# A change to a kernel

A Trainium2 kernel in raw Bass. Each change is traced through the code before it is run; then its result is given, and at the end why.

## The inputs

From the reference program:

~~~python
D_MODEL = 1024
BATCH = 1
SEQ = 256
DEPTH = 2
GRID_W = 64
CTX_LEN = 256
HEAD_DIM = 64
BLK = 128
WINDOW = 128
ROPE_THETA = 10000.0
EPS = 1e-6
NEG = -1e30
N_HEADS_A = 8
N_KV_A = 2
GROUP_A = N_HEADS_A // N_KV_A
N_HEADS_B = 8
N_KV_B = 2
GROUP_B = N_HEADS_B // N_KV_B
QA_W = N_HEADS_A * HEAD_DIM
KVA_W = N_KV_A * HEAD_DIM
QB_W = N_HEADS_B * HEAD_DIM
KVB_W = N_KV_B * HEAD_DIM
IN_AB = QA_W + 2 * KVA_W + QB_W + 2 * KVB_W
AB_SPLITS = (QA_W, QA_W + KVA_W, QA_W + 2 * KVA_W, QA_W + 2 * KVA_W + QB_W, QA_W + 2 * KVA_W + QB_W + KVB_W)
MIX_AB = QA_W + QB_W
N_HEADS_C = 8
DV_C = 2 * HEAD_DIM
IN_C = 3 * N_HEADS_C * DV_C
MIX_C = N_HEADS_C * DV_C
N_GROUPS = 4
EXPERTS_PER_GROUP = 8
N_EXPERTS = N_GROUPS * EXPERTS_PER_GROUP
TOP_K = 2
D_EXPERT = 512
N_EVEN = (DEPTH + 1) // 2
N_ODD = DEPTH // 2
NSA_HEADS = 8
NSA_KV_GROUPS = 2
NSA_HEAD_DIM = 64
NSA_BRANCHES = 3
CMP_BLOCK = 32
CMP_STRIDE = 16
CMP_HIDDEN = 256
SEL_BLOCK = 64
N_SELECT = 16
N_LOCAL = 2
MLA_HEADS = 8
def setup_inputs(seed=0):
    out = dict(first_inputs(seed))
    for name, value in second_inputs(seed + 1).items():
        if name != "x":
            out[name + "_2"] = value
    return out
def setup_inputs(seed=0):
    import zlib
    import numpy as np
    out = dict(_drawn_inputs(seed))
    spreads = {}
    factors = {'norm_mix': 3.235,
     'qn_a': 8.0,
     'kn_a': 8.0,
     'sink_a': 8.0,
     'qn_b': 8.0,
     'kn_b': 8.0,
     'qn_c': 6.568,
     'kn_c': 6.87,
     'lam_c': 2.722,
     'b_group': 5.61,
     'b_expert': 8.0,
     'cmp_pos_k_2': 7.8,
     'mla_q_norm_2': 8.0,
     'mla_kv_norm_2': 3.194,
     'nsa_out_norm_2': 4.353,
     'mla_out_norm_2': 4.192,
     'mlp_norm_2': 2.843}
    for name, (base, spread) in spreads.items():
        noise = np.random.default_rng([zlib.crc32(name.encode()), seed]).standard_normal(out[name].shape)
        drawn = base * np.exp(spread * noise) if base else spread * noise
        out[name] = __import__('jax').numpy.asarray(drawn.astype(out[name].dtype))
    for name, factor in factors.items():
        out[name] = (out[name] * factor).astype(out[name].dtype)
    return out
~~~

## The kernel

This version passes the check below. Parts that the changes do not touch are left out, as marked.

~~~python
from contextlib import ExitStack, contextmanager
import numpy as np
import concourse.bass as bass
from concourse import mybir
P = 128
D = 1024
KB = D // P
DEPTH = 2
SEQ = 256
CTX = 256
TOK = SEQ + CTX
HD = 64
NEG = -1e30
EPS = 1e-6
GROUPS, PER_GROUP, EXPERTS = 4, 8, 32
ROUTES = GROUPS + EXPERTS
SLOTS = 64
# ... lines 18 to 43 left out
    at, out = 0, {}
    for name, width in spec:
# ... lines 46 to 79 left out
class Slots:
    def __init__(self):
        self.places, self.at, self.count, self.user = EARLY_PLACES, 0, 0, {}
    def resize(self, size):
        self.places, self.at = list(range(size)), 0
    def take(self):
        slot = self.places[self.at % len(self.places)]
        before = self.user.get(slot)
# ... lines 88 to 92 left out
    def __init__(self, sem, unit=1):
        self.sem, self.unit, self.n, self.laps = sem, unit, 0, []
    def value(self, back=0):
        value = (self.n - back) * self.unit
        if not self.laps:
            return max(value, 0)
        for i, per in self.laps:
            if per:
                value = value + i * (per * self.unit)
        return value
    def next(self, more=1):
        self.n += more
        return self.value()
# ... lines 106 to 117 left out
def build(nc, t):
# ... lines 119 to 123 left out
    with ctx:
        def sb(name, shape, dt=f32):
            return ctx.enter_context(nc.sbuf_tensor(name, shape, dt))
        def sem(name):
            return ctx.enter_context(nc.semaphore(name))
        par, con = sb("par", [P, par_w]), sb("con", [P, con_w])
        ring = sb("ring", [P, RING, CHUNK])
        X = sb("X", [P, 4, D])
        hT = sb("hT", [P, KB, TOK])
        gate = sb("gate", [P, 2, 2, D])
        rows = sb("rows", [P, 4, D])
        arena = sb("arena", [P, 18432])
        psum = ctx.enter_context(nc.psum_tensor("psum", [P, 8, 512], f32))
        def pa(name, at=0, width=None):
            o, w = par_at[name]
            return par[:, o + at:o + at + (width or w - at)]
        def co(name, at=0, width=None):
            o, w = con_at[name]
            return con[:, o + at:o + at + (width or w - at)]
        ident = co("ident")
        cpad = sb("cpad", [P, KB, 32])
        modT = [sb(f"modT{l}", [P, 48, 2]) for l in range(DEPTH)]
# ... lines 146 to 152 left out
        gain = sb("gain", [P, 2, KB, 2])
# ... lines 154 to 177 left out
        R = [rows[:, 0, 0:512], rows[:, 0, 512:1024]]
# ... lines 179 to 186 left out
        pick = arena[:, 10240:11264].rearrange("p (b t n) -> p b t n", b=2, t=4)
        share = arena[:, 11264:12288].rearrange("p (b t n) -> p b t n", b=2, t=4)
# ... lines 189 to 192 left out
        ySlot = arena[:, 14336:15360]
# ... lines 194 to 199 stand in the diff
        qT2 = arena[:, 3584:4608].rearrange("p (h n) -> p h n", h=4)
# ... lines 201 to 237 left out
        mm_v, v_free = sem("mm_v"), sem("v_free")
        mm_a, a_free = sem("mm_a"), sem("a_free")
        v_step, a_step, p_step = sem("v_step"), sem("a_step"), sem("p_step")
        c_ready, mod_row = sem("c_ready"), sem("mod_row")
        x_tile = sem("x_tile")
        x_ready, ss_ready, rs_done, xn_ready, gain_ready = (sem(n) for n in ("x_ready", "ss_ready", "rs_done", "xn_ready", "gain_ready"))
        hs_ready, hs_done, rows_ready = sem("hs_ready"), sem("hs_done"), sem("rows_ready")
        att_s, att_m, att_e, att_t, att_tv, att_ta, att_pv, att_o = (
            sem(n) for n in ("att_s", "att_m", "att_e", "att_t", "att_tv", "att_ta", "att_pv", "att_o"))
        ab_scored, ab_biased, ab_exp, ab_inverse, ab_spread, ab_copied, ab_turned, ab_tv, ab_ta, ab_pv, ab_out = (
            sem("ab_" + n) for n in ("scored", "biased", "exp", "inverse", "spread", "copied", "turned", "tv", "ta", "pv", "out"))
        c_scored, c_biased, c_exp, c_mixed, c_turned, c_ta, c_pv, c_out = (
            sem("c_" + n) for n in ("scored", "biased", "exp", "mixed", "turned", "ta", "pv", "out"))
        routed, exp_ready, chosen, pick_ready, sil_ready = (
            sem(n) for n in ("routed", "exp_ready", "chosen", "pick_ready", "sil_ready"))
        final_in, c_in = sem("final_in"), sem("c_in")
        cleared, blanked, x_zeroed, x_placed, x_scattered, x_turned = (sem(n) for n in ("cleared", "blanked", "x_zeroed", "x_placed", "x_scattered", "x_turned"))
        x_fetched = [sem(f"x_fetched{b}") for b in range(2)]
        gate_columns, gate_turned, gate_taken, gate_stored, gate_in = (
            sem("gate_" + n) for n in ("columns", "turned", "taken", "stored", "in"))
        kv_turned = sem("kv_turned")
        o_turned, o_taken, mix_ready, mix_done = (sem(n) for n in ("o_turned", "o_taken", "mix_ready", "mix_done"))
        rounds_ready = sem("rounds_ready")
        late = [{n: sem(f"late_{n}{l}") for n in ("loaded", "free", "product", "v", "a", "step", "round", "added")} for l in range(2)]
# ... lines 262 to 327 left out
        def width(g):
# ... lines 329 to 333 left out
        def _(pool):
# ... lines 335 to 344 left out
            def rsqrt_rows(nt):
                pool.wait_ge(ss_ready, ss.next())
                rsqrt(rstd[:, 0, 0:nt], sumsq[:, 0, 0:nt], D).then_inc(rs_done, 1)
            def rsqrt_half(r):
                pool.wait_ge(ss_ready, ss.next())
                rsqrt(rstd[:, 0, 2 * r:2 * r + 2], sumsq[:, 0, 2 * r:2 * r + 2], D).then_inc(rs_done, 1)
# ... lines 351 to 365 left out
            def clear(nt):
                pool.memset(shareT[:, 0:nt, :], 0.0)
                pool.memset(ySlot, 0.0)
                pool.memset(facc[:, 0:nt, :], 0.0).then_inc(cleared, 1)
            def dispatch():
                pool.wait_ge(x_zeroed, 16)
                pool.wait_ge(x_placed, 1)
                for m in range(4):
                    for j in range(2):
                        at = bass.IndirectOffsetOnAxis(ap=x_index[:, 2 * m + j:2 * m + j + 1], axis=0)
                        pool.indirect_dma_start(x_rows, at, hrow[:, m, :], None).then_inc(x_scattered, 16)
            rsqrt_rows(4)
# ... lines 378 to 384 stand in the diff
            rsqrt_heads(2 * 2 + 2 * 4, HD)
# ... lines 386 to 388 left out
            rsqrt_rows(2)
            for l in range(DEPTH):
                rsqrt_rows(2)
# ... lines 392 to 400 left out
        def _(act):
# ... lines 402 to 405 left out
            exps_in, routing = Tally(att_m), Tally(routed)
# ... lines 407 to 409 left out
            def so_far(sem):
                return own.setdefault(sem.name, Tally(sem)).next()
# ... lines 412 to 415 left out
            def squares(tiles):
                for m, tile in enumerate(tiles):
                    act.wait_ge(x_tile, tile_in.next())
                    inst = act.activation(rows[:, m, :], X[:, tile, :], ACT.Square, accum_out=sumsq[:, 0, m:m + 1])
                inst.then_inc(ss_ready, 1)
                act.wait_ge(ss_ready, so_far(ss_ready))
            def square(tile, last):
                act.wait_ge(x_tile, tile_in.next())
                inst = act.activation(rows[:, tile, :], X[:, tile, :], ACT.Square, accum_out=sumsq[:, 0, tile:tile + 1])
# ... lines 425 to 438 stand in the diff
                for m in range(2):
                    act.wait_ge(x_tile, tile_in.next())
                    act.activation(arena[:, D * m:D * m + D], X[:, 2 + m, :], ACT.Square, accum_out=sumsq[:, 0, m:m + 1]).then_inc(ss_ready, 1)
                    act.wait_ge(ss_ready, so_far(ss_ready))
            def start():
                act.wait_ge(c_in, 16)
                act.wait_ge(zeroed, 1)
                act.activation(cpad[:, :, 0:2], pa("c").rearrange("p (k r) -> p k r", r=2), ACT.Silu).then_inc(c_ready, 1)
# ... lines 447 to 456 left out
            def norm(n, which, tiles):
                act.wait_ge(gain_ready, n + 1)
                for r in (1, 0)[2 - len(tiles) // 2:]:
                    cols = slice(SEQ * (len(tiles) // 2 - 1 - r), SEQ * (len(tiles) // 2 - r))
                    for k in (2, 6):
                        act.wait_ge(mm_a, jobs.next())
                        bank = next_bank()
                        for j in range(2):
                            inst = act.activation(hT[:, k + j, cols], bank[:, SEQ * j:SEQ * j + SEQ], ACT.Identity,
                                                  bias=modT[n // 2][:, 24 * which + k + j, r:r + 1], scale=gain[:, which, k + j, r:r + 1])
                        inst.then_inc(a_free, 1)
                        act.wait_ge(a_free, so_far(a_free))
# ... lines 469 to 542 left out
            def heads_ab():
                for j in range(12):
# ... lines 545 to 549 left out
                    inst = act.activation(qT[:, q0:q0 + nq, cols], bank[:, 0:P * nq].rearrange("p (h n) -> p h n", h=nq), ACT.Copy)
                    if b["k"]:
                        g0 = b["k"][1]
                        inst = act.activation(kD[:, g0:g0 + 2, cols], bank[:, 256:512].rearrange("p (g n) -> p g n", g=2), ACT.Copy)
                    inst.then_inc(a_free, 1)
                    act.wait_ge(a_free, so_far(a_free))
            def heads_c():
# ... lines 557 to 563 stand in the diff
                            cols = slice(P * (tile - 2), P * (tile - 2) + P)
                            act.activation(qC[:, 4 * c:4 * c + 4, cols], bank, ACT.Copy).then_inc(a_free, 1)
                            act.wait_ge(a_free, so_far(a_free))
                        else:
                            act.activation(kT[:, 4 * c - 8:4 * c - 4, P * tile:P * tile + P], bank, ACT.Copy).then_inc(a_free, 1)
                            act.wait_ge(a_free, so_far(a_free))
            def attention(groups):
                def exps(g):
# ... lines 572 to 576 left out
                    for u in range(heads):
                        at = score_at(g, u)
                        inst = act.activation(probs[:, b % 2, nk * u:nk * u + nk], s[:, at:at + nk], ACT.Exp,
                                              bias=nbias[:, b, u:u + 1], scale=g["scale"], accum_out=psums[:, b, u:u + 1])
# ... lines 581 to 593 left out
            def attention_ab():
                def exps(n):
# ... lines 596 to 601 left out
                    for u in range(heads):
                        inst = act.activation(probs_ab[b][:, nk * u:nk * u + nk], s[:, nk * u:nk * u + nk], ACT.Exp,
                                              bias=nbias[:, b, u:u + 1], accum_out=psums[:, b, u:u + 1])
# ... lines 605 to 626 left out
            def attention_c():
                def exps(n):
                    b = n % 4
                    act.wait_ge(c_biased, n + 1)
                    for u in range(2):
                        inst = act.activation(probs_c[b][:, 512 * u:512 * u + 512], psum[:, 2 * (n % 2) + u, :], ACT.Exp,
                                              bias=nbias[:, b, u:u + 1], accum_out=psums[:, b, u:u + 1])
# ... lines 634 to 648 left out
            def lam_exp():
                act.wait_ge(routed, routing.next())
                act.activation(lam[:, 2:4], lam[:, 0:2], ACT.Exp).then_inc(exp_ready, 1)
                act.wait_ge(exp_ready, so_far(exp_ready))
            def outputs_T(nt, gains=None):
                for k in range(1, KB, 2):
                    act.wait_ge(mm_a, jobs.next())
                    bank = next_bank()
                    scale = 1.0 if gains is None else gains[:, 0:1]
                    act.activation(hT[:, k, 0:P * nt], bank[:, 0:P * nt], ACT.Copy, scale=scale).then_inc(a_free, 1)
# ... lines 659 to 666 stand in the diff
                                          bias=route[:, 2, tile, 0:1], accum_out=route[:, 2, tile, 1:2])
                inst.then_inc(exp_ready, 1)
                act.wait_ge(exp_ready, so_far(exp_ready))
                for tile in range(nt):
                    for h in range(2):
                        act.wait_ge(mm_a, jobs.next())
                        bank = next_bank()
# ... lines 674 to 682 stand in the diff
                        act.activation(xgT[:, b, 4 * h:4 * h + 4, :], psum[:, 5 + h, :].rearrange("p (k n) -> p k n", k=4),
                                  ACT.Copy).then_inc(a_free, 1)
# ... lines 685 to 723 left out
            norm(0, 0, [0, 1, 2, 3])
# ... lines 725 to 729 left out
            moe(0)
# ... lines 731 to 737 stand in the diff
            attention_c()
# ... lines 739 to 752 left out
        def _(dve):
# ... lines 754 to 759 left out
            def so_far(sem):
                return own.setdefault(sem.name, Tally(sem)).next()
# ... lines 762 to 800 left out
            def with_bias(l, c, bank):
                bias = pa("b_mod", at=6 * KB * l, width=6 * KB)[:, 4 * c:4 * c + 4, None].to_broadcast([P, 4, 2])
# ... lines 803 to 821 left out
            def scaled_rows(nt):
                dve.wait_ge(rs_done, norms_done.next())
                for m in range(nt):
                    dve.tensor_scalar(xn[:, m, :], X[:, 4 - nt + m, :], rstd[:, 0, m:m + 1], None, ALU.mult).then_inc(xn_ready, 1)
                    dve.wait_ge(xn_ready, so_far(xn_ready))
            def norm(n, which, tiles):
                dve.wait_ge(gain_ready, n + 1)
                for r in (1, 0)[2 - len(tiles) // 2:]:
                    cols = slice(SEQ * (len(tiles) // 2 - 1 - r), SEQ * (len(tiles) // 2 - r))
                    for k in (0, 4):
                        dve.wait_ge(mm_v, jobs.next())
                        bank = next_bank()
                        for j in range(2):
                            inst = dve.tensor_scalar(hT[:, k + j, cols], bank[:, SEQ * j:SEQ * j + SEQ], gain[:, which, k + j, r:r + 1],
                                                     modT[n // 2][:, 24 * which + k + j, r:r + 1], ALU.mult, ALU.add)
                        inst.then_inc(v_free, 1)
                        dve.wait_ge(v_free, so_far(v_free))
            def scaled_half(r):
                dve.wait_ge(rs_done, norms_done.next())
# ... lines 841 to 853 stand in the diff
                return ap.rearrange("p (h n) -> p h n", n=n)
# ... lines 855 to 883 left out
            def heads_ab():
                for j in range(12):
# ... lines 886 to 897 left out
                    if tile >= 2:
                        tab = slice(HD * (tile - 2), HD * (tile - 2) + HD)
# ... lines 900 to 920 left out
            def heads_c():
                j = 0
# ... lines 923 to 929 stand in the diff
                            dve.wait_ge(used, chunks.next(2))
                        else:
                            dve.wait_ge(mm_v, jobs.next())
# ... lines 933 to 938 left out
                        if tile >= 2:
                            tab = slice(HD * (tile - 2), HD * (tile - 2) + HD)
# ... lines 941 to 971 left out
                        dve.tensor_scalar(nbias[:, b, 0:heads], mx[:, b, 0:heads], -g["scale"], None, ALU.mult).then_inc(att_m, 1)
# ... lines 973 to 975 left out
                        dve.scalar_tensor_tensor(nbias[:, b, 0:heads], mx[:, b, 0:heads], -g["scale"], nsink[:, h:h + heads], ALU.mult, ALU.min).then_inc(v_step, 1)
# ... lines 977 to 1031 left out
            def attention_ab():
                def maxima(n):
# ... lines 1034 to 1049 left out
                    top, bias = (x[:, b, 0:heads].rearrange("p (s t) -> p s t", s=2) for x in (mx, nbias))
# ... lines 1051 to 1129 left out
            def rms_rows(heads, scratch):
# ... lines 1131 to 1138 left out
                for tile in range(2):
                    dve.wait_ge(hs_done, heads_done.next())
                    scale = rstd[:, at[tile], 0:heads, None].to_broadcast([P, heads, D // heads])
# ... lines 1142 to 1153 left out
            def add_output(which, tiles):
                dve.wait_ge(gate_in, 16 if len(tiles) == 4 else 48)
                for c in range(2):
                    cols = slice(512 * c, 512 * c + 512)
                    for tile in tiles:
                        if tile == 3:
                            dve.wait_ge(used, chunks.next(2))
                        else:
                            dve.wait_ge(mm_v, jobs.next())
                        bank = next_bank()
                        dve.tensor_tensor(TMP, bank, gate[:, which, 1 if tile < 2 else 0, cols], ALU.mult).then_inc(v_free, 1)
                        dve.wait_ge(v_free, so_far(v_free))
# ... lines 1166 to 1171 stand in the diff
                def tab(a, w=EXPERTS, at=0):
                    return route[:, a, 0:nt, at:at + w]
                def over(ap, w):
                    return ap.to_broadcast([P, nt, w])
                def one_hot(dst, src, best, rank, w, scratch):
# ... lines 1177 to 1180 left out
                    dve.tensor_reduce(tab(2, 1, 8), scratch, AX, ALU.max).then_inc(v_step, 1)
                    dve.wait_ge(v_step, so_far(v_step))
                    dve.tensor_tensor(dst, scratch, over(tab(2, 1, 8), w), ALU.is_equal).then_inc(v_step, 1)
                    dve.wait_ge(v_step, so_far(v_step))
                dve.wait_ge(mm_v, jobs.next())
                bank = next_bank()
                br = pa("b_route", at=ROUTES * l, width=ROUTES)[:, None, :].to_broadcast([P, nt, ROUTES])
                dve.tensor_tensor(tab(0, ROUTES), bank[:, 0:ROUTES * nt].rearrange("p (t e) -> p t e", t=nt), br, ALU.add).then_inc(v_free, 1)
                dve.wait_ge(v_free, so_far(v_free))
                lg, le = tab(0, 4), tab(0, EXPERTS, 4)
                dve.tensor_reduce(tab(2, 1, 5), lg, AX, ALU.max).then_inc(v_step, 1)
                dve.wait_ge(v_step, so_far(v_step))
# ... lines 1193 to 1207 stand in the diff
                one_hot(tab(8), tab(6), tab(2, 1, 6), co("rank_e"), EXPERTS, tab(7))
                dve.scalar_tensor_tensor(tab(7), tab(8), 2 * NEG, tab(6), ALU.mult, ALU.add).then_inc(v_step, 1)
                dve.wait_ge(v_step, so_far(v_step))
                dve.tensor_reduce(tab(2, 1, 7), tab(7), AX, ALU.max).then_inc(v_step, 1)
                dve.wait_ge(v_step, so_far(v_step))
# ... lines 1213 to 1221 stand in the diff
                dve.wait_ge(v_step, so_far(v_step))
                dve.tensor_tensor(tab(2, 1, 9), tab(2, 1, 9), tab(2, 1, 1), ALU.mult).then_inc(v_step, 1)
                dve.wait_ge(v_step, so_far(v_step))
                dve.reciprocal(tab(2, 1, 10), tab(2, 1, 9)).then_inc(v_step, 1)
# ... lines 1226 to 1233 stand in the diff
                dve.wait_ge(v_step, so_far(v_step))
                dve.tensor_tensor(tab(12), tab(0), tab(1), ALU.add).then_inc(v_step, 1)
                dve.wait_ge(v_step, so_far(v_step))
# ... lines 1237 to 1252 stand in the diff
                product, silu, steps = Tally(s["product"]), Tally(s["a"]), {s[n].name: Tally(s[n]) for n in ("v", "step", "round", "added")}
                own.update(steps)
                at = route[:, 15, 0:nt, 0:EXPERTS]
                rounds = steps[s["round"].name]
                per = {product: 5, silu: 3, steps[s["v"].name]: 5, steps[s["step"].name]: 1, steps[s["added"].name]: 2 * nt}
                with dve.If(count > 0):
                    dve.memset(facc[:, 0:nt, :], 0.0).then_inc(s["round"], 1)
                    dve.wait_ge(s["round"], so_far(s["round"]))
                    with laps(dve, nt, {**{t: EXPERTS * n for t, n in per.items()}, rounds: 1}):
# ... lines 1262 to 1299 left out
                return gate[:, 1, 1 if tile + 2 * l < 2 else 0, :]
# ... lines 1301 to 1309 stand in the diff
                    for e in range(2):
                        slots = co("slot", width=SLOTS)[:, None, :].to_broadcast([P, nt, SLOTS])
                        col = route[:, 13, 0:nt, bass.ds(e0 + e, 1)].to_broadcast([P, nt, SLOTS])
                        inst = dve.tensor_tensor(d[:, :, e, :], slots, col, ALU.is_equal)
                    if weigh:
                        inst.then_inc(v_step, 1)
                        dve.wait_ge(v_step, so_far(v_step))
                        for e in range(2):
                            col = route[:, 12, 0:nt, bass.ds(e0 + e, 1)].to_broadcast([P, nt, SLOTS])
                            inst = dve.tensor_tensor(d[:, :, e, :], d[:, :, e, :], col, ALU.mult)
                    if signal:
                        inst.then_inc(pick_ready, 1)
                        dve.wait_ge(pick_ready, so_far(pick_ready))
# ... lines 1323 to 1330 left out
                def places():
                    def tab(a, w=EXPERTS, at=0):
                        return route[:, a, 0:nt, at:at + w]
# ... lines 1334 to 1336 left out
                    dve.tensor_tensor(tab(5), tab(5), tab(7), ALU.add).then_inc(v_step, 1)
                    dve.wait_ge(v_step, so_far(v_step))
                    for j in range(2):
                        dve.tensor_tensor(tab(6), tab(8 + j), tab(5), ALU.mult).then_inc(v_step, 1)
                        dve.wait_ge(v_step, so_far(v_step))
                        dve.tensor_reduce(x_place[:, j:8:2], tab(6), AX, ALU.add).then_inc(v_step, 1)
                        dve.wait_ge(v_step, so_far(v_step))
                    dve.tensor_tensor(x_place[:, :], x_place[:, :], spill[:, 0:1].to_broadcast([P, 8]), ALU.min).then_inc(v_step, 1)
                    dve.wait_ge(v_step, so_far(v_step))
# ... lines 1346 to 1356 stand in the diff
                dve.memset(mark[:, 0:1], 0.0).then_inc(late[l]["free"], 1)
                dve.wait_ge(late[l]["free"], so_far(late[l]["free"]))
                count = dve.value_load(late_rounds[0:1, 0:1], min_val=0, max_val=nt)
# ... lines 1360 to 1459 left out
            def project2(l):
# ... lines 1461 to 1529 left out
                def windows_of(w, name):
                    pos = pa(name, at=16 * l, width=16)
# ... lines 1532 to 1633 left out
                mod_columns(1, c)
# ... lines 1635 to 1641 stand in the diff
            outputs_T(2, sub8)
# ... lines 1643 to 1654 left out
        def _(pe):
            v_done, a_done = Tally(v_free), Tally(a_free)
            vi, ai, slots = [0], [0], Slots()
# ... lines 1658 to 1662 left out
            def v_bank():
                v_done.n += 1
                vi[0] += 1
                return psum[:, (vi[0] - 1) % 4, :]
# ... lines 1667 to 1709 left out
            def norm(nt):
                for half in range(nt // 2):
                    pe.wait_ge(xn_ready, xn_in.next(2))
                    for k in range(0, KB, 2):
                        if k % 4:
                            pe.wait_ge(a_free, a_done.value(back=3))
                            bank = a_bank()
                        else:
                            pe.wait_ge(v_free, v_done.value(back=3))
                            bank = v_bank()
                        for j in range(2):
                            for m in range(2):
                                inst = transpose(bank[:, SEQ * j + P * m:SEQ * j + P * m + P], xn[:, 2 * half + m, P * (k + j):P * (k + j) + P])
                        inst.then_inc(mm_a if k % 4 else mm_v, 1)
            def turned_half(r):
                pe.wait_ge(xn_ready, xn_in.next(2))
                for k in range(0, KB, 2):
                    if k % 4:
                        pe.wait_ge(a_free, a_done.value(back=3))
                        bank = a_bank()
                    else:
                        pe.wait_ge(v_free, v_done.value(back=3))
                        bank = v_bank()
                    for j in range(2):
                        for m in range(2):
                            inst = transpose(bank[:, SEQ * j + P * m:SEQ * j + P * m + P], xn_of[r][:, m, P * (k + j):P * (k + j) + P])
                    inst.then_inc(mm_a if k % 4 else mm_v, 1)
# ... lines 1737 to 1753 left out
            def heads(blocks, tiles_of, turn, modulate=False, context_behind=None):
# ... lines 1755 to 1757 left out
                for c in range(blocks):
# ... lines 1759 to 1762 left out
                    tiles = tiles_of(c)
# ... lines 1764 to 1982 left out
            def output(tiles, rows_in=0):
                nt = len(tiles)
                if rows_in:
                    pe.wait_ge(rows_ready, rws.next(rows_in))
                    for k in range(KB):
# ... lines 1988 to 1990 left out
                        else:
                            pe.wait_ge(v_free, v_done.value(back=3))
                            bank = v_bank()
                        for m in range(nt):
                            inst = transpose(bank[:, P * m:P * m + P], oA[:, m, P * k:P * k + P])
                        inst.then_inc(mm_a if k % 2 else mm_v, 1)
                else:
                    pe.wait_ge(ab_out, 8)
                pe.wait_ge(v_free, v_done.value())
                pe.wait_ge(a_free, a_done.value())
# ... lines 2001 to 2006 stand in the diff
                loads, rows_v, rows_a, added = Tally(s["loaded"], 16), Tally(s["v"]), Tally(s["a"]), Tally(s["added"])
# ... lines 2008 to 2011 left out
                with pe.If(count > 0):
                    pe.wait_ge(v_free, v_done.value())
                    pe.wait_ge(a_free, a_done.value())
                    with laps(pe, nt, {t: EXPERTS * n for t, n in per.items()}):
                        with laps(pe, EXPERTS, per):
# ... lines 2017 to 2047 left out
                            pe.wait_ge(s["added"], added.next(2 * nt))
# ... lines 2049 to 2065 stand in the diff
                        bank = a_bank()
                        for k in range(4):
                            inst = transpose(bank[:, P * k:P * k + P], hT[:, 4 * h + k, P * m:P * m + P])
                        inst.then_inc(mm_a, 1)
# ... lines 2070 to 2083 stand in the diff
                def gather(b, h, first=False):
                    for k in range(4):
                        for m in range(nt):
                            kk = 4 * h + k
                            inst = pe.matmul(psum[:, 5 + h, P * k:P * k + P], hrow[:, m, P * kk:P * kk + P], pick[:, b, m, :],
# ... lines 2089 to 2092 left out
                    a_done.n += 1
# ... lines 2094 to 2355 left out
        def _(sp):
            freed = Tally(used)
            slots = Slots()
            def load(src):
                slot, before = slots.take()
# ... lines 2361 to 2373 left out
            def experts(l):
# ... lines 2375 to 2381 left out
                def token_rows(pair, b):
                    sp.dma_start(x_slots[b], x_rows[bass.ds(P * pair, P), :]).then_inc(x_fetched[b], 16)
                slots.resize(EXPERT_RING)
                for j in range(EXPERT_RING):
                    if j == RING:
                        sp.wait_ge(x_ready, 1 + l)
                        if l == 0:
                            gate_load(gate[:, 1], 1, 0, 2)
# ... lines 2390 to 2396 stand in the diff
                    token_rows(1, 1)
                first, after = slots.count, PAIRS // 2 - 1
                with sp.Fori(0, after) as i:
                    freed.laps, turned.laps = [(i, 24)], [(i, 2)]
                    for j in range(EXPERT_RING, EXPERT_RING + 24):
                        chunk(2 * i + j // 12, j % 12)
                        if l == 0 and j in (11, 23):
                            turned.n = 1 + j // 12
                            sp.wait_ge(x_turned, turned.value())
# ... lines 2406 to 2527 left out
~~~

## The check

Each version is built for the chip and then run in the instruction-level simulator with its race detector on. The run must end, and the outputs must be finite and agree with the reference within bounds. A version can fail by a data race, a semaphore race, a deadlock, NaN or inf, wrong values, a read of memory that it has not written, or a refusal by the build. The simulator fills memory that was never written with NaN and refuses most reads of bytes that still belong to an earlier tile.

## Change 1, to the kernel above

~~~diff
--- before.py
+++ after.py
@@ -194,6 +194,7 @@
         yLate = hT[:, 4:6, :].rearrange("p a n -> p (a n)")
         shareLate = hT[:, 6, :].rearrange("p (t n) -> p t n", t=4)
         route = arena[:, 15360:18432].rearrange("p (a t e) -> p a t e", a=16, t=4)
+        counted = arena[:, 15360 + 14 * 192:15360 + 15 * 192 + 48].rearrange("p (t e) -> p t e", e=48)
         mark = sb("mark", [P, 2])
         late_rounds = sb("late_rounds", [1, 1], i32)
         PR = arena[:, 0:2 * IN2].rearrange("p (t n) -> p t n", t=2)
@@ -378,7 +379,8 @@
             rsqrt_heads(12, HD)
             pool.wait_ge(ab_out, 8)
             clear(4)
-            rsqrt_rows(4)
+            rsqrt_half(0)
+            rsqrt_half(1)
             dispatch()
             rsqrt_half(1)
             rsqrt_half(0)
@@ -425,14 +427,14 @@
                 if last:
                     inst.then_inc(ss_ready, 1)
                     act.wait_ge(ss_ready, so_far(ss_ready))
-            def turned_half(r):
-                act.wait_ge(gain_ready, 3)
+            def turned_half(l, which, r):
+                act.wait_ge(gain_ready, 2 * l + which + 1)
                 for k in (2, 6):
                     act.wait_ge(mm_a, jobs.next())
                     bank = next_bank()
                     for j in range(2):
                         inst = act.activation(hT[:, k + j, SEQ * r:SEQ * r + SEQ], bank[:, SEQ * j:SEQ * j + SEQ], ACT.Identity,
-                                              bias=modT[1][:, k + j, 1 - r:2 - r], scale=gain[:, 0, k + j, 1 - r:2 - r])
+                                              bias=modT[l][:, 24 * which + k + j, 1 - r:2 - r], scale=gain[:, which, k + j, 1 - r:2 - r])
                     inst.then_inc(a_free, 1)
                     act.wait_ge(a_free, so_far(a_free))
             def final_squares():
@@ -557,7 +559,7 @@
                 for c in range(4):
                     for tile in range(4) if c >= 2 else (2, 3):
                         if (c, tile) == (0, 3):
-                            turned_half(0)
+                            turned_half(1, 0, 0)
                         act.wait_ge(mm_a, jobs.next())
                         bank = next_bank().rearrange("p (h n) -> p h n", h=4)
                         if c < 2:
@@ -659,8 +661,20 @@
                     act.wait_ge(a_free, so_far(a_free))
             def moe(l):
                 nt = 4 - 2 * l
-                squares([0, 1, 2, 3][2 * l:])
-                norm(2 * l + 1, 1, [0, 1, 2, 3][2 * l:])
+                def second_weight():
+                    act.wait_ge(routed, routing.next())
+                    act.activation(route[:, 2, 0:nt, 4:5], route[:, 2, 0:nt, 3:4], ACT.Exp).then_inc(exp_ready, 1)
+                    act.wait_ge(exp_ready, so_far(exp_ready))
+                if l:
+                    squares([2, 3])
+                    norm(3, 1, [2, 3])
+                else:
+                    square(0, False)
+                    square(1, True)
+                    square(2, False)
+                    turned_half(0, 1, 0)
+                    square(3, True)
+                    turned_half(0, 1, 1)
                 act.wait_ge(routed, routing.next())
                 for tile in range(nt):
                     inst = act.activation(route[:, 1, tile, 0:4], route[:, 0, tile, 0:4], ACT.Exp,
@@ -674,9 +688,8 @@
                         act.activation(hrow[:, tile, :].rearrange("p (k q) -> p q k", k=KB)[:, 64 * h:64 * h + 64, :],
                                        bank.rearrange("p (q k) -> p q k", k=KB), ACT.Copy).then_inc(a_free, 1)
                         act.wait_ge(a_free, so_far(a_free))
-                act.wait_ge(routed, routing.next())
-                act.activation(route[:, 2, 0:nt, 4:5], route[:, 2, 0:nt, 3:4], ACT.Exp).then_inc(exp_ready, 1)
-                act.wait_ge(exp_ready, so_far(exp_ready))
+                        if 2 * tile + h + 1 == nt:
+                            second_weight()
                 def gathered(b):
                     for h in range(2):
                         act.wait_ge(mm_a, jobs.next())
@@ -731,7 +744,7 @@
             square(2, False)
             square(3, True)
             square(0, False)
-            turned_half(1)
+            turned_half(1, 0, 1)
             square(1, True)
             heads_c()
             chunks.n += 12
@@ -841,13 +854,13 @@
                 for m in (2 * r, 2 * r + 1):
                     dve.tensor_scalar(xn_of[r][:, m - 2 * r, :], X[:, m, :], rstd[:, 0, m:m + 1], None, ALU.mult).then_inc(xn_ready, 1)
                     dve.wait_ge(xn_ready, so_far(xn_ready))
-            def turned_half(r):
+            def turned_half(l, which, r):
                 for k in (0, 4):
                     dve.wait_ge(mm_v, jobs.next())
                     bank = next_bank()
                     for j in range(2):
-                        inst = dve.tensor_scalar(hT[:, k + j, SEQ * r:SEQ * r + SEQ], bank[:, SEQ * j:SEQ * j + SEQ], gain[:, 0, k + j, 1 - r:2 - r],
-                                                 modT[1][:, k + j, 1 - r:2 - r], ALU.mult, ALU.add)
+                        inst = dve.tensor_scalar(hT[:, k + j, SEQ * r:SEQ * r + SEQ], bank[:, SEQ * j:SEQ * j + SEQ], gain[:, which, k + j, 1 - r:2 - r],
+                                                 modT[l][:, 24 * which + k + j, 1 - r:2 - r], ALU.mult, ALU.add)
                     inst.then_inc(v_free, 1)
                     dve.wait_ge(v_free, so_far(v_free))
             def h64(ap, n=HD):
@@ -923,7 +936,7 @@
                 scaled_half(0)
                 for c in range(6):
                     if c == 1:
-                        turned_half(0)
+                        turned_half(1, 0, 0)
                     tiles = (2, 3) if c < 2 else (0, 1, 2, 3)
                     for tile in tiles:
                         if tile == 3:
@@ -1166,6 +1179,11 @@
                         done = x_tile if c else v_step
                         dve.tensor_tensor(X[:, tile, cols], X[:, tile, cols], TMP, ALU.add).then_inc(done, 1)
                         dve.wait_ge(done, so_far(done))
+                        if c and len(tiles) == 4 and tile:
+                            if tile % 2:
+                                scaled_half(tile // 2)
+                            if tile > 1:
+                                turned_half(0, 1, tile - 2)
                 dve.memset(mark[:, 0:1], 0.0).then_inc(x_ready, 1)
                 dve.wait_ge(x_ready, so_far(x_ready))
             def choose(l, nt):
@@ -1193,15 +1211,13 @@
                 dve.tensor_scalar(tab(2, 1, 0), tab(2, 1, 5), -1.0, None, ALU.mult).then_inc(routed, 1)
                 dve.wait_ge(routed, so_far(routed))
                 one_hot(tab(3, 4), lg, tab(2, 1, 5), co("rank_g"), 4, tab(4, 4))
-                inside = tab(5).rearrange("p t (g e) -> p t g e", g=GROUPS)
+                dve.tensor_scalar(tab(4, 4), tab(3, 4), -NEG, NEG, ALU.mult, ALU.add).then_inc(v_step, 1)
+                dve.wait_ge(v_step, so_far(v_step))
                 for tile in range(nt):
-                    dve.tensor_copy(inside[:, tile], route[:, 3, tile, 0:4, None].to_broadcast([P, GROUPS, PER_GROUP])).then_inc(v_step, 1)
-                    dve.wait_ge(v_step, so_far(v_step))
-                dve.tensor_tensor(tab(6), le, tab(5), ALU.mult).then_inc(v_step, 1)
-                dve.wait_ge(v_step, so_far(v_step))
-                dve.tensor_scalar(tab(7), tab(5), -NEG, NEG, ALU.mult, ALU.add).then_inc(v_step, 1)
-                dve.wait_ge(v_step, so_far(v_step))
-                dve.tensor_tensor(tab(6), tab(6), tab(7), ALU.add).then_inc(v_step, 1)
+                    inside = route[:, 4, tile, 0:4, None].to_broadcast([P, GROUPS, PER_GROUP])
+                    inst = dve.tensor_tensor(route[:, 6, tile, 0:EXPERTS].rearrange("p (g e) -> p g e", g=GROUPS),
+                                             route[:, 0, tile, 4:ROUTES].rearrange("p (g e) -> p g e", g=GROUPS), inside, ALU.add)
+                inst.then_inc(v_step, 1)
                 dve.wait_ge(v_step, so_far(v_step))
                 dve.tensor_reduce(tab(2, 1, 6), tab(6), AX, ALU.max).then_inc(v_step, 1)
                 dve.wait_ge(v_step, so_far(v_step))
@@ -1213,9 +1229,7 @@
                 dve.tensor_tensor(tab(2, 1, 3), tab(2, 1, 7), tab(2, 1, 6), ALU.subtract).then_inc(routed, 1)
                 dve.wait_ge(routed, so_far(routed))
                 one_hot(tab(9), tab(7), tab(2, 1, 7), co("rank_e"), EXPERTS, tab(10))
-                dve.tensor_tensor(tab(11), tab(8), tab(9), ALU.add).then_inc(v_step, 1)
-                dve.wait_ge(v_step, so_far(v_step))
-                dve.tensor_copy(tab(10), tab(11)).then_inc(chosen, 1)
+                dve.tensor_tensor(tab(14), tab(8), tab(9), ALU.add).then_inc(chosen, 1)
                 dve.wait_ge(chosen, so_far(chosen))
                 dve.wait_ge(exp_ready, exp_in.next(2))
                 dve.tensor_scalar(tab(2, 1, 9), tab(2, 1, 4), 1.0, None, ALU.add).then_inc(v_step, 1)
@@ -1226,8 +1240,6 @@
                 dve.wait_ge(v_step, so_far(v_step))
                 dve.tensor_tensor(tab(2, 1, 11), tab(2, 1, 10), tab(2, 1, 4), ALU.mult).then_inc(v_step, 1)
                 dve.wait_ge(v_step, so_far(v_step))
-                dve.memset(route[:, 12:14, :, :], -1.0).then_inc(v_step, 1)
-                dve.wait_ge(v_step, so_far(v_step))
                 dve.tensor_tensor(tab(0), tab(8), over(tab(2, 1, 10), EXPERTS), ALU.mult).then_inc(v_step, 1)
                 dve.wait_ge(v_step, so_far(v_step))
                 dve.tensor_tensor(tab(1), tab(9), over(tab(2, 1, 11), EXPERTS), ALU.mult).then_inc(v_step, 1)
@@ -1237,16 +1249,18 @@
                 dve.wait_ge(mm_v, jobs.next())
                 bank = next_bank()
                 pos = bank[:, 0:EXPERTS * nt].rearrange("p (t e) -> p t e", t=nt)
-                dve.scalar_tensor_tensor(tab(7), pos, 1.0, tab(11), ALU.add, ALU.mult).then_inc(v_step, 1)
+                dve.scalar_tensor_tensor(tab(7), pos, 1.0, tab(14), ALU.add, ALU.mult).then_inc(v_step, 1)
                 dve.wait_ge(v_step, so_far(v_step))
                 dve.tensor_scalar(tab(13), tab(7), -1.0, None, ALU.add).then_inc(v_step, 1)
                 dve.wait_ge(v_step, so_far(v_step))
-                fullest = route[:, 14, 0, 0:1]
+                return bank
+            def count_rounds(l, nt, bank):
+                fullest = route[:, 11, 0, 0:1]
                 dve.tensor_reduce(fullest, bank[:, EXPERTS * nt:EXPERTS * nt + EXPERTS], AX, ALU.max).then_inc(v_free, 1)
                 dve.wait_ge(v_free, so_far(v_free))
-                dve.tensor_scalar(route[:, 14, 0, 1:2], fullest, float(SLOTS), float(nt), ALU.is_gt, ALU.mult).then_inc(v_step, 1)
-                dve.wait_ge(v_step, so_far(v_step))
-                dve.tensor_copy(late_rounds[:, :], route[0:1, 14, 0, 1:2]).then_inc(rounds_ready, 1)
+                dve.tensor_scalar(route[:, 11, 0, 1:2], fullest, float(SLOTS), float(nt), ALU.is_gt, ALU.mult).then_inc(v_step, 1)
+                dve.wait_ge(v_step, so_far(v_step))
+                dve.tensor_copy(late_rounds[:, :], route[0:1, 11, 0, 1:2]).then_inc(rounds_ready, 1)
                 dve.wait_ge(rounds_ready, so_far(rounds_ready))
             def late_rows(l, nt, count):
                 s = late[l]
@@ -1301,9 +1315,12 @@
             def moe(l):
                 nt = 4 - 2 * l
                 tiles = [0, 1, 2, 3][2 * l:]
-                scaled_rows(nt)
-                norm(2 * l + 1, 1, tiles)
-                choose(l, nt)
+                dve.memset(counted[:, nt, :], 0.0).then_inc(v_step, 1)
+                dve.wait_ge(v_step, so_far(v_step))
+                if l:
+                    scaled_rows(nt)
+                    norm(2 * l + 1, 1, tiles)
+                totals = choose(l, nt)
                 dve.wait_ge(cleared, l + 1)
                 def selector(dst, e0, weigh, signal):
                     d = dst[:, 0:nt, :].rearrange("p t (e s) -> p t e s", e=2)
@@ -1346,11 +1363,13 @@
                     dve.tensor_copy(x_index[:, :], x_place[:, :]).then_inc(x_placed, 1)
                 if l == 0:
                     selector(pick[:, 0], 0, False, True)
+                    count_rounds(l, nt, totals)
                     places()
                     selector(share[:, 0], 0, True, True)
                 else:
-                    selector(pick[:, 0], 0, False, False)
-                    selector(share[:, 0], 0, True, True)
+                    selector(pick[:, 0], 0, False, True)
+                    count_rounds(l, nt, totals)
+                    selector(share[:, 0], 0, True, False)
                     selector(pick[:, 1], 2, False, True)
                 dve.tensor_scalar(route[:, 15, 0:nt, 0:EXPERTS], route[:, 13, 0:nt, 0:EXPERTS], P - SLOTS, None, ALU.add).then_inc(v_step, 1)
                 dve.wait_ge(v_step, so_far(v_step))
@@ -1635,7 +1654,7 @@
             take_gates(1)
             add_output(0, [0, 1, 2, 3])
             moe(0)
-            turned_half(1)
+            turned_half(1, 0, 1)
             heads_c()
             attention_c()
             rms_rows(8, [arena[:, 16384:17408], arena[:, 17408:18432]])
@@ -2001,6 +2020,8 @@
                 for c in range(2):
                     w = k512(weights(2))
                     for m in range(nt):
+                        if c and m == 3:
+                            turned_half(0)
                         columns512(w, m, m == nt - 1)
             def late_products(l, nt, count):
                 s = late[l]
@@ -2049,17 +2070,23 @@
                 pe.end_ifs()
             def moe(l):
                 nt = 4 - 2 * l
-                norm(nt)
+                wr = pa("w_route", at=KB * ROUTES * l, width=KB * ROUTES).rearrange("p (k e) -> p k e", k=KB)
+                def logits(bank, tiles):
+                    for m in tiles:
+                        for k in range(KB):
+                            inst = pe.matmul(bank[:, ROUTES * m:ROUTES * m + ROUTES], hT[:, k, P * m:P * m + P], wr[:, k, :],
+                                             start=k == 0, stop=k == KB - 1)
+                    return inst
+                if l:
+                    norm(nt)
+                else:
+                    pe.wait_ge(v_free, v_done.value(back=1))
+                    pe.wait_ge(a_free, a_done.value())
+                    logits(psum[:, (vi[0] + 2) % 4, :], (0, 1))
+                    turned_half(1)
                 pe.wait_ge(v_free, v_done.value())
                 pe.wait_ge(a_free, a_done.value())
-                pe.wait_ge(v_free, v_done.value(back=3))
-                bank = v_bank()
-                wr = pa("w_route", at=KB * ROUTES * l, width=KB * ROUTES).rearrange("p (k e) -> p k e", k=KB)
-                for m in range(nt):
-                    for k in range(KB):
-                        inst = pe.matmul(bank[:, ROUTES * m:ROUTES * m + ROUTES], hT[:, k, P * m:P * m + P], wr[:, k, :],
-                                         start=k == 0, stop=k == KB - 1)
-                inst.then_inc(mm_v, 1)
+                logits(v_bank(), (2, 3) if l == 0 else (0, 1)).then_inc(mm_v, 1)
                 for m in range(nt):
                     for h in range(2):
                         pe.wait_ge(a_free, a_done.value(back=3))
@@ -2070,14 +2097,10 @@
                 pe.wait_ge(chosen, choice.next())
                 pe.wait_ge(v_free, v_done.value(back=3))
                 bank = v_bank()
-                for m in range(nt):
-                    out = bank[:, EXPERTS * m:EXPERTS * m + EXPERTS]
-                    for j in range(m):
-                        pe.matmul(out, co("ones"), route[:, 11, j, 0:EXPERTS], start=j == 0, stop=False)
-                    pe.matmul(out, co("before"), route[:, 11, m, 0:EXPERTS], start=m == 0, stop=True)
-                for m in range(nt):
-                    inst = pe.matmul(bank[:, EXPERTS * nt:EXPERTS * nt + EXPERTS], co("ones"), route[:, 11, m, 0:EXPERTS],
-                                     start=m == 0, stop=m == nt - 1)
+                pe.matmul(bank[:, 0:EXPERTS * (nt + 1)], co("before"), counted[:, 0:nt + 1, 0:EXPERTS], start=True, stop=False)
+                for m in reversed(range(nt)):
+                    inst = pe.matmul(bank[:, EXPERTS * (m + 1):EXPERTS * (nt + 1)], co("ones"), counted[:, 0:nt - m, 0:EXPERTS],
+                                     start=False, stop=m == 0)
                 inst.then_inc(mm_v, 1)
                 pe.wait_ge(v_free, v_done.value())
                 pe.wait_ge(a_free, a_done.value())
@@ -2390,7 +2413,7 @@
                             gate_load(gate[:, 0, 0:1], 0, 1, 1)
                         else:
                             gate_load(gate[:, 1, 0:1], 1, 1, 1)
-                        sp.wait_ge(ss_ready, 2 + 3 * l)
+                        sp.wait_ge(ss_ready, 3 + 3 * l)
                     chunk(0, j)
                 if l == 0:
                     sp.wait_ge(x_scattered, 16 * 8)
~~~

### Trace

1. Hunks in order.
- `counted`: a view of arena 18048:18288 in rows of 48. It covers route table 14 and tile 0 of table 15.
- Pool: `rsqrt_rows(4)` in moe(0) becomes `rsqrt_half(0)`, `rsqrt_half(1)` (`ss_ready`, `rs_done`).
- ACT: `turned_half(l, which, r)`, new squares order in moe(0), and `second_weight` moved earlier (`routed`, `exp_ready`).
- DVE: `turned_half` is generalised. `add_output` gains scaled/turned halves after c=1 tiles 1, 2, 3.
- DVE `choose`: the group mask is added rather than multiplied, the mask sum goes to `tab(14)`, and the -1 memset of tables 12 and 13 is dropped. `count_rounds` is split out and uses table 11.
- DVE `moe`: a memset of `counted[:, nt]`, and for l=1 the selector signals move.
- PE: `turned_half(0)` sits inside `output`, the logits are split, and `nt + 1` position matmuls (five at nt=4) replace the old ones.
- SP: waits for `ss_ready` 3+3l.

2. Do the `ss_ready`/`rs_done` counts agree? The first norm gives ss=1. In moe(0), `square(1, True)` gives 2 and `square(3, True)` gives 3. Pool takes 2 and 3 with its two halves and then posts `rs_done` 2 and 3. DVE's `scaled_half(0)` and `scaled_half(1)` take 2 and 3. Layer 1's halves give 4 and 5, and moe(1)'s squares give 6. SP's `3 + 3 * l` gives 3 and 6, each the last square. Consistent.

3. Can the interleave in `output` deadlock? PE at c=1 issues m=0,1,2 and then `turned_half(0)`, which waits `xn_in.next(2)`: 4 from the first norm, now 6. DVE adds tiles 0 and 1 (x_tile 1, 2), and ACT's `square(1, True)` fires. Pool answers and `scaled_half(0)` posts two `xn_ready`. DVE adds tile 2, then `turned_half(0, 1, 0)`. ACT does `square(2, False)` and its own `turned_half(0, 1, 0)`. PE goes on to m=3, which DVE takes through `used`. `square(3, True)` leads to `scaled_half(1)`, xn_ready 8, PE's `turned_half(1)`. Each wait is met by an earlier item, so there is no cycle. Layer 1 has two output tiles, so neither `m == 3` nor `len(tiles) == 4` fires there.

4. Do the V banks match? PE order is m0, m1, m2, t(k=0), t(k=4), m3. DVE order is tile 0, 1, 2, two turned banks, tile 3. They agree, and only tile 3 is taken off `used`, as before. The A banks carry k=2 and k=6 on both PE and ACT.

5. Is hT overwritten while still needed? `turned_half(0)` writes columns 0:256. The m=0 and m=1 products precede the transposes on PE, and the Trainium skill's TensorE page states that matmuls complete in program order, so `mm_v`/`mm_a` cover those reads. The m=3 product uses its own token tile, assuming the unprinted `columns512` takes tile m's columns. Half 1 is written only after PE's turn that follows all outputs, while the early logits read only 0:256.

6. Is the early logits bank free? With vi=V after m3, the bank is (V+2)%4, last used by index V-2, which is t(k=4). `v_done.value(back=1)` leaves only m3 unfreed, so that bank is free and both DVE half-writes are done; the full `a_free` wait covers ACT's. `turned_half(1)` takes V and V+1, then `v_bank()` returns V+2, the same bank. The later `start=True` clears bits, not data, per the skill's PSUM page, so tiles 0 and 1 keep finished sums. The full waits before the second logits replace the removed `back=3` wait.

7. DVE's `turned_half` lacks the `gain_ready` wait that `norm` had. Who writes gain? Pool's printed sequence from `rsqrt_rows(4)` through `dispatch()` has no gain work, and ACT itself waits on `gain_ready`; the producer line is left out. The order suggests DVE, in which case program position before `add_output`, with DVE's own waits in between, serves. Index check: norm's r=1 goes to columns 0:256, and the new code uses `1 - r` with r=0. Same, with offset `24 * which`.

8. Position matmuls, nt=4. The first writes 160 columns: before·c0..c3 and before·0, since `counted[:, 4]` is zeroed. m=3 adds ones·c0 to 128:160. m=2 adds c0,c1 to 96:160. m=1 adds c0..c2 to 64:160. m=0 adds c0..c3 to 32:160. Tile 3 gets c0+c1+c2, tile 2 gets c0+c1, tile 1 gets c0, and the total gets all four. One `start=True` sets the bits for all 160 columns, so the rest accumulate. For nt=2 the zero block is `counted[:, 2]`, cleared afresh. The moving operand is [P,5,32] against a flat 160-column output: equal counts, one bank.

9. Is the zero block safe? DVE writes table 15 only after its `mm_v` wait on these matmuls. The memset itself comes earlier than any old route write, at arena 18240:18288 (l=0). PE may still be reading `xn_of[1]` for k=6 then. Its address is left out, so an overlap can be neither shown nor excluded. For l=1 the range 18144:18192 lies in the `rms_rows` scratch, which DVE used earlier.

10. Mask arithmetic: 1·1e30-1e30 is 0 and 0 gives -1e30, so `tab(6)` is the logit or about -1e30, equal to before. One increment closes four tile writes in DVE's strict FIFO.

11. `second_weight` runs when `2 * tile + h + 1 == nt`: tile 1, h=1 for l=0; tile 0, h=1 for l=1. DVE reaches its second `routed` with no need of ACT's remaining banks, and its `exp_in.next(2)` comes later. No cycle.

12. `count_rounds` frees the totals bank after the first pick. PE's full `v_free` wait only lasts longer, and DVE needs nothing from PE in between. Table 11's old readers shown in the diff are gone; lines 1334 to 1336 are not shown.

13. For l=1 the signals are pick0 and pick1 in place of share0 and pick1: still two. share0 is now covered by pick1's signal. If PE read share0 after the first signal only, that would race, but those PE lines are left out. DVE's in-order signal covering the preceding unsignalled selector is sound per the strict FIFO.

14. Dropped -1 fill: the printed readers use expert columns 0:32 and tiles 0:nt, all written by `tab(12)` and `tab(13)`. A lookahead past expert 31 is not visible.

15. The printed counters, banks and arithmetic all close. Remaining risks are the `xn_of` address against the early memset and share0's signal. The riskiest new access is the early write to hT half 0, closed by the transposes following m=0 and m=1 on PE before `mm_v`/`mm_a`. The forecast is a pass.

Verdict before the run: it passes the check (chance of passing: 75 in 100).

### Result

The version failed with a data race.

~~~text
RaceCondition: Single-core race (core 0)
READ(arena) without proper synchronization with prior op WRITE(arena) which is Activation instruction #163, but this READ is only synchronized with Activation instructions through #162. The current op is SDMA packets on SWDGE queue 0 (qPoolDynamic) engines 0,1,2,3,4,5,6,7,8,9,10,11,12,13,14,15 (#5 on engine 0).
Prior Instruction I-568 : ACT Activation wait:S[mm_a]>=25 out=[dt.float32@arena_set+2048:[[18432, 128], [1, 64], [128, 8]]] in=[dt.float32@psum_set+2048:[[4096, 128], [1, 512]], 0, 1, 0] func=ActivationFunctionType.Copy  update:S[a_free]++1
Current Instruction I-136 :  PL DMACopy out=[dt.float32@x_rows_set:[[1024, 2176], [1, 1024]]] in=[dt.float32@arena_set+2048:[[18432, 128], [1, 1024]], dt.int32@x_index_set+4:[[8, 128], [1, 1]], R[Pool_last_index_134]] queue=qPoolDynamic mode=Copy oob_is_err=True cce_op=AluOpType.bypass single_packet=False ant_dge_precooked=False  update:S[x_scattered]+=16
~~~

## Trying a fix

The Pool scatter I-136 takes index column 4 (`m = 2`, `j = 0`) and reads `hrow[:, 2, :]` at arena 2048, which ACT #163 (I-568, `mm_a` 25) writes for tile 2, `h = 0`. Pool is ordered only through #162. Pool's only route to these copies is `x_placed` from DVE, and DVE knew of them through `exp_in.next(2)`. With `if 2 * tile + h + 1 == nt` the second exp follows tile 1, `h = 1`, so four copies come after it; PE's full `a_free` wait comes only after the position matmuls' `mm_v`. `x_placed`, or another wait in Pool ahead of the scatters, must again cover all eight copies. A full `a_free` wait on PE before those matmuls passes that order through `mm_v`, keeps the early exp, and uses PE's own tally instead of a literal count in Pool.

~~~diff
--- before.py
+++ after.py
@@ -2098,4 +2098,5 @@
                 pe.wait_ge(v_free, v_done.value(back=3))
                 bank = v_bank()
+                pe.wait_ge(a_free, a_done.value())
                 pe.matmul(bank[:, 0:EXPERTS * (nt + 1)], co("before"), counted[:, 0:nt + 1, 0:EXPERTS], start=True, stop=False)
                 for m in reversed(range(nt)):
~~~

Every copy into `hrow` now precedes the position matmuls, whose `mm_v` DVE awaits before `places` posts `x_placed`. The same count is awaited a few lines later, so no tally moves. ACT needs only the second `routed`, which DVE posts before `chosen`, so no cycle forms. What remains is a fault that this one hid, chiefly layer 1's unsignalled `share[:, 0]`, whose PE readers are left out; a pass is likely. Chance of passing: 83 in 100.

The patched version passed the check.

The pass confirms that ordering all eight copies before the position matmuls ends the race; the patched version was not run on a chip. The wait is a cure with more order than `dispatch` needs: those matmuls and DVE's work on them lose their overlap with the last copies, in layer 1 too, where no scatter runs. "ACT needs only the second `routed`" is false: ACT also awaits `mm_a`, from transposes that PE has already issued.

## Why change 1 failed

A reader on another engine is safe only if the chain of semaphores behind its wait reaches the last write that it reads. Before the change, `second_weight`'s lines stood below the copy loop, so `exp_ready` came after all eight copies and DVE passed that order on through `x_placed`.

PE's path did not make up for the move: `a_done.value(back=3)` before the eighth transpose proves 7 - 3 = 4 copies, and the position matmuls' `mm_v` carried no more. A chip could scatter stale rows: the Trainium skill's overview calls unsynchronised access to the same memory a real hazard.

The trace in hindsight. Step 11 went wrong. It found the right trip, "tile 1, h=1 for l=0", and asked only whether the earlier `second_weight` could make a cycle. It did not ask what else `exp_ready` ordered, and no step visited `dispatch` as a reader of `hrow`. Step 15's list of remaining risks therefore leaves out the access that failed; it wrongly names the early write to `hT` as the riskiest new access, and its forecast of a pass was wrong.

Two printed places would have shown the race: `dispatch`, which waits for `x_zeroed` and `x_placed` and then reads `hrow[:, m, :]` for m up to 3, and the removed lines below the copy loop.

Of the deciding recounts, those of steps 2, 6 and 8 hold. The open questions about `xn_of` and share0's signal name no fault that the message shows, and the patched version passes with those lines unchanged.

To carry over. When a signalling instruction is moved earlier past writes on its own engine, list each reader, through every later semaphore in the chain, that had relied on it to order those writes, and recount how many writes it still covers.
